# A change to a kernel

A Trainium2 kernel in Tile. Each change is traced through the code before it is run; then its result is given, and at the end why.

## The reference

~~~python
import jax, jax.numpy as jnp
from jax import lax
import numpy as np
D_MODEL = 1024
BATCH = 1
SEQ = 1024
DEPTH = 1
POOL_WIDTH = 512
POOL_WINDOWS = (2, 4, 8, 16)
N_POOL_GROUPS = len(POOL_WINDOWS)
POOL_GROUP = POOL_WIDTH // N_POOL_GROUPS
N_Q_HEADS = 8
N_KV_HEADS = 2
HEAD_DIM = 64
Q_GROUP = N_Q_HEADS // N_KV_HEADS
Q_WIDTH = N_Q_HEADS * HEAD_DIM
KV_WIDTH = N_KV_HEADS * HEAD_DIM
WINDOW = 128
BLOCK = 128
N_BRANCHES = 2
IN_WIDTH = POOL_WIDTH + Q_WIDTH + 2 * KV_WIDTH + N_BRANCHES * D_MODEL
D_FF = ((8 * D_MODEL + 3 * 256 - 1) // (3 * 256)) * 256
EPS = 1e-6
kernel_name = "hybrid_pool_swa_gated_encoder"
def rms_norm(x, gain):
    xf = x.astype(jnp.float32)
    y = xf * lax.rsqrt(jnp.mean(xf * xf, axis=-1, keepdims=True) + EPS)
    return (y * gain.astype(jnp.float32)).astype(x.dtype)
def alibi_slopes():
    h = jnp.arange(1, N_Q_HEADS + 1, dtype=jnp.float32)
    return jnp.exp2(-8.0 * h / N_Q_HEADS)
def multiscale_pool(z, w_group, scale):
    B, S, _ = z.shape
    zf = z.astype(jnp.float32)
    cs = jnp.pad(jnp.cumsum(zf, axis=1), ((0, 0), (1, 0), (0, 0)))
    t = jnp.arange(S)
    outs = []
    for g, w in enumerate(POOL_WINDOWS):
        sl = slice(g * POOL_GROUP, (g + 1) * POOL_GROUP)
        lo = jnp.clip(t - w // 2, 0, S)
        hi = jnp.clip(t + w // 2, 0, S)
        csg = cs[..., sl]
        count = (hi - lo).astype(jnp.float32)[None, :, None]
        mean = (csg[:, hi] - csg[:, lo]) / count
        outs.append(mean - zf[..., sl])
    d = jnp.stack(outs, axis=2).astype(z.dtype)
    y = jnp.einsum("bsgc,gcd->bsgd", d, w_group).reshape(B, S, POOL_WIDTH)
    return y * scale
def band_blocks(t, nb):
    B = t.shape[0]
    t = jnp.pad(t, ((0, 0), (BLOCK, BLOCK), (0, 0), (0, 0)))
    t = t.reshape(B, nb + 2, BLOCK, N_KV_HEADS, HEAD_DIM)
    return jnp.concatenate([t[:, :-2], t[:, 1:-1], t[:, 2:]], axis=2)
def windowed_gqa(q, k, v, sink):
    B, S, _ = q.shape
    nb = S // BLOCK
    qb = (q * (HEAD_DIM ** -0.5)).reshape(B, nb, BLOCK, N_KV_HEADS, Q_GROUP, HEAD_DIM)
    kb = band_blocks(k.reshape(B, S, N_KV_HEADS, HEAD_DIM), nb)
    vb = band_blocks(v.reshape(B, S, N_KV_HEADS, HEAD_DIM), nb)
    scores = jnp.einsum("bnqhgd,bnkhd->bnhgqk", qb, kb).astype(jnp.float32)
    a = jnp.arange(BLOCK)[:, None]
    c = jnp.arange(3 * BLOCK)[None, :]
    absdist = jnp.abs(a - c + BLOCK)
    kpos = (jnp.arange(nb)[:, None] - 1) * BLOCK + jnp.arange(3 * BLOCK)[None, :]
    kvalid = (kpos >= 0) & (kpos < S)
    mask = (absdist <= WINDOW)[None, :, :] & kvalid[:, None, :]
    slopes = alibi_slopes().reshape(N_KV_HEADS, Q_GROUP)[:, :, None, None]
    scores = scores - slopes * absdist.astype(jnp.float32)
    scores = jnp.where(mask[None, :, None, None, :, :], scores, -jnp.inf)
    sink_l = sink.astype(jnp.float32).reshape(N_KV_HEADS, Q_GROUP)[:, :, None, None]
    m = jnp.maximum(jnp.max(scores, axis=-1, keepdims=True), sink_l)
    p = jnp.exp(scores - m)
    denom = jnp.sum(p, axis=-1, keepdims=True) + jnp.exp(sink_l - m)
    p = (p / denom).astype(v.dtype)
    out = jnp.einsum("bnhgqk,bnkhd->bnqhgd", p, vb)
    return out.reshape(B, S, Q_WIDTH)
def setup_inputs(seed: int = 0) -> dict:
    key = jax.random.key(seed)
    ks = jax.random.split(key, 16)
    f32 = jnp.float32
    def dense(k, shape, fan_in):
        return jax.random.normal(k, shape, f32) * (fan_in ** -0.5)
    def gain(k, shape):
        return 1.0 + 0.05 * jax.random.normal(k, shape, f32)
    return {
        "x": jax.random.normal(ks[0], (BATCH, SEQ, D_MODEL), f32),
        "norm_mix": gain(ks[1], (DEPTH, D_MODEL)),
        "w_in": dense(ks[2], (DEPTH, D_MODEL, IN_WIDTH), D_MODEL),
        "w_pool_group": dense(ks[3], (DEPTH, N_POOL_GROUPS, POOL_GROUP, POOL_GROUP), POOL_GROUP),
        "pool_scale": gain(ks[4], (DEPTH, POOL_WIDTH)),
        "sink": 0.5 * jax.random.normal(ks[5], (DEPTH, N_Q_HEADS), f32),
        "w_pool_branch": dense(ks[6], (DEPTH, POOL_WIDTH, D_MODEL), POOL_WIDTH),
        "w_attn_branch": dense(ks[7], (DEPTH, Q_WIDTH, D_MODEL), Q_WIDTH),
        "w_out": dense(ks[8], (DEPTH, D_MODEL, D_MODEL), D_MODEL),
        "norm_ffn": gain(ks[9], (DEPTH, D_MODEL)),
        "w_ffn_gate": dense(ks[10], (DEPTH, D_MODEL, D_FF), D_MODEL),
        "w_ffn_up": dense(ks[11], (DEPTH, D_MODEL, D_FF), D_MODEL),
        "w_ffn_down": dense(ks[12], (DEPTH, D_FF, D_MODEL), D_FF),
        "norm_final": gain(ks[13], (D_MODEL,)),
    }
def reference(x, norm_mix, w_in, w_pool_group, pool_scale, sink, w_pool_branch,
              w_attn_branch, w_out, norm_ffn, w_ffn_gate, w_ffn_up, w_ffn_down, norm_final):
    splits = [POOL_WIDTH,
              POOL_WIDTH + Q_WIDTH,
              POOL_WIDTH + Q_WIDTH + KV_WIDTH,
              POOL_WIDTH + Q_WIDTH + 2 * KV_WIDTH,
              POOL_WIDTH + Q_WIDTH + 2 * KV_WIDTH + D_MODEL]
    h = x
    for l in range(DEPTH):
        u = rms_norm(h, norm_mix[l])
        proj = u @ w_in[l]
        z_pool, q, k, v, g_pool, g_attn = jnp.split(proj, splits, axis=-1)
        y_pool = multiscale_pool(z_pool, w_pool_group[l], pool_scale[l]) @ w_pool_branch[l]
        y_attn = windowed_gqa(q, k, v, sink[l]) @ w_attn_branch[l]
        merged = jax.nn.sigmoid(g_pool) * y_pool + jax.nn.sigmoid(g_attn) * y_attn
        h = h + merged @ w_out[l]
        u = rms_norm(h, norm_ffn[l])
        h = h + (jax.nn.silu(u @ w_ffn_gate[l]) * (u @ w_ffn_up[l])) @ w_ffn_down[l]
    return rms_norm(h, norm_final)
_drawn_inputs = setup_inputs
def setup_inputs(seed=0):
    import zlib
    import numpy as np
    out = dict(_drawn_inputs(seed))
    spreads = {}
    factors = {'sink': 8.0}
    for name, (base, spread) in spreads.items():
        noise = np.random.default_rng([zlib.crc32(name.encode()), seed]).standard_normal(out[name].shape)
        drawn = base * np.exp(spread * noise) if base else spread * noise
        out[name] = __import__('jax').numpy.asarray(drawn.astype(out[name].dtype))
    for name, factor in factors.items():
        out[name] = (out[name] * factor).astype(out[name].dtype)
    return out
~~~

## The kernel

This version passes the check below. Parts that the changes do not touch are left out, as marked.

~~~python
# ... lines 1 to 4 stand in the diff
from concourse.masks import make_identity
from concourse._compat import with_exitstack
F32 = mybir.dt.float32
F32R = mybir.dt.float32r
I32 = mybir.dt.int32
AF = mybir.ActivationFunctionType
ALU = mybir.AluOpType
P = 128
S = 1024
D = 1024
KT = D // P
NT = S // P
HALF = 512
POOL_WINDOWS = (2, 4, 8, 16)
NH = 8
HD = 64
FF = 2816
NF = FF // P
EPS = 1e-6
# ... lines 24 to 28 left out
PAD = 8
SPILL = 14
TAIL = 4
STEPS = (0, 0, 1, 1, 1, 1, 1, 1, 1, 1, 2, 2, 1, 1, 2, 2, 2, 2, 2)
# ... lines 33 to 38 stand in the diff
                   w_attn_branch, w_out, norm_ffn, w_ffn_gate, w_ffn_up, w_ffn_down, norm_final, out):
    nc = tc.nc
    x, out = x[0], out[0]
    w_in, w_out = w_in[0], w_out[0]
    w_pb, w_ab = w_pool_branch[0], w_attn_branch[0]
    w_g, w_u, w_d = w_ffn_gate[0], w_ffn_up[0], w_ffn_down[0]
    const = ctx.enter_context(tc.tile_pool(name="const", bufs=1))
    wpool = ctx.enter_context(tc.tile_pool(name="wpool", bufs=1))
    psum = ctx.enter_context(tc.tile_pool(name="psum", bufs=8, space=bass.MemoryType.PSUM))
    dram = ctx.enter_context(tc.tile_pool(name="dram", bufs=1, space=bass.MemoryType.DRAM))
    h_dram = dram.tile([S, D], F32, name="h_dram")
# ... lines 50 to 53 left out
    p_dram = dram.tile([512, S], F32, name="p_dram")
    def bank(name="b"):
        return psum.tile([P, 512], F32, tag="b", name=name)
    def as32(t):
        return t.bitcast(F32)
    def split(src, hi, lo, scale=None, eng=None):
        if scale is None:
            ins = nc.scalar.copy(out=hi, in_=src)
            (eng or nc.vector).tensor_tensor(out=lo, in0=src, in1=as32(hi), op=ALU.subtract)
        else:
            ins = nc.scalar.activation(out=hi, in_=src, func=AF.Copy, scale=scale)
            nc.vector.scalar_tensor_tensor(out=lo, in0=src, scalar=scale, in1=as32(hi),
                                           op0=ALU.mult, op1=ALU.subtract)
        return ins.ins
    specs, ready = [], []
    state = {"used": 0}
    def raw_tile():
        return wpool.tile([P, 1024], F32, tag="raw", bufs=4, name="raw")
    def load_cols(w, k0, c0, width=256):
        raw = raw_tile()[:, :4 * width].rearrange("p (k c) -> p k c", c=width)
        nc.sync.dma_start(out=raw, in_=w[k0 * P:(k0 + 4) * P, c0:c0 + width].rearrange("(k p) c -> p k c", p=P))
        return raw
    def split_chunk(src, eng=None):
        hi = wpool.tile([P, 512], F32R, tag="whi", bufs=4, name="whi")
        lo = wpool.tile([P, 512], F32R, tag="wlo", bufs=4, name="wlo")
        if len(src.shape) == 3:
            split(src, hi.rearrange("p (k c) -> p k c", c=P), lo.rearrange("p (k c) -> p k c", c=P), eng=eng)
        else:
            split(src, hi, lo, eng=eng)
        return hi, lo
    def ahead(n):
        for _ in range(n):
            if len(ready) < len(specs):
                ready.append(specs[len(ready)]())
    def weights():
        i = state["used"]
        if i == len(ready):
            ahead(1)
        state["used"] = i + 1
        got, ready[i] = ready[i], None
        return got
    ORDER = ("P1", "P2", "P5", "P6", "P7", "P3", "P4")
    A_OF = {"P1": "A11", "P2": "A12", "P3": "S4", "P4": "A22", "P5": "S1", "P6": "S2", "P7": "S3"}
# ... lines 97 to 104 left out
        (b11, b12), (b21, b22) = blocks[unit]
# ... lines 106 to 121 left out
    def queue_products(sequence, columns, kinds, eng_of=lambda unit: None):
        for unit, prod in sequence:
            specs.append(lambda unit=unit, prod=prod: block_weights(
                *columns(unit), unit, prod, kinds.get(unit, "whole"), eng_of(unit)))
    psb, sb = {}, {}
    def product(unit, prod, combos, tile_of, dest, result, cols=slice(0, HALF), w=None):
        wh, wl = w or weights()
        key = (unit, BANK[prod])
        opening = prod not in ("P2", "P3", "P4")
        if opening and key not in psb:
            psb[key] = bank(BANK[prod])
        ps = psb[key][:, cols]
        hi, lo = combos[A_OF[prod]]
# ... lines 135 to 139 left out
        add = dict(op=ALU.add)
        if prod == "P1":
            if (unit, "s1") not in sb:
                sb[unit, "s1"] = tile_of("s1", unit)
# ... lines 144 to 151 left out
            nc.vector.tensor_tensor(out=sb[unit, "s1"], in0=ps, in1=sb[unit, "s1"], **add)
        elif prod == "P7":
            t = tile_of("t3", unit)
            nc.vector.tensor_tensor(out=t, in0=ps, in1=sb[unit, "s1"], **add)
# ... lines 156 to 160 left out
            nc.vector.tensor_tensor(out=out, in0=ps, in1=sb[unit, "s1"], **add)
# ... lines 162 to 164 left out
            nc.vector.tensor_tensor(out=out, in0=ps, in1=sb[unit, "s1"], **add)
            result(unit, 1, 0, out)
    def mm3(ps, wh, wl, xh, xl, first, last):
        nc.tensor.matmul(ps, wh, xh, start=first, stop=False)
        nc.tensor.matmul(ps, wh, xl, start=False, stop=False)
        nc.tensor.matmul(ps, wl, xh, start=False, stop=last)
# ... lines 171 to 173 left out
    mhalf = const.tile([P, 1], F32, name="mhalf")
# ... lines 175 to 179 left out
    nsink = const.tile([P, NH], F32, name="nsink")
    psc = const.tile([P, 4], F32, name="psc")
    def rstd_of(ssq, pool):
        ms = pool.tile([P, 1], F32, tag="ms", bufs=2, name="ms")
        nc.vector.tensor_scalar(out=ms, in0=ssq, scalar1=1.0 / D, scalar2=EPS, op0=ALU.mult, op1=ALU.add)
        rstd = pool.tile([P, 1], F32, tag="rstd", bufs=2, name="rstd")
        nc.gpsimd.tensor_tensor(out=rstd, in0=ms, in1=mhalf, op=ALU.pow)
        return rstd
# ... lines 188 to 194 left out
    def half_of(half):
        return slice(half * HALF, (half + 1) * HALF)
# ... lines 197 to 199 left out
    deferred = ["q23", ("g", 6), ("g", 7)]
    kinds = {u: "early" for u in early_units}
    kinds.update({u: "deferred" for u in deferred})
    sequence = [(u, p) for i in range(2) for p in ORDER[:2] for u in early_units[2 * i:2 * i + 2]]
    sequence += [(u, p) for p in ORDER[2:] for u in early_units[:2]]
    sequence += [(u, p) for u in early_units[2:] for p in ORDER[2:]]
# ... lines 206 to 212 stand in the diff
    combos = {}
    a1 = [big.tile([P, 8, HALF], F32R, tag="big", name="a1") for _ in range(2)]
    for i, name in enumerate(("A11", "A12")):
        combos[name] = tuple(t[:, 4 * i:4 * i + 4] for t in a1)
# ... lines 217 to 224 stand in the diff
    vv = {}
    def in_dest(unit, row, col):
        if unit in ("z01", "z23"):
            g = 2 * (unit == "z23") + col
            return zt[g][:, PAD + row * HALF:PAD + (row + 1) * HALF]
        return None
    def in_result(unit, row, col, src):
        sl = half_of(row)
# ... lines 233 to 239 stand in the diff
                nc.scalar.copy(out=in_dest(unit, 0, 0), in_=src)
        elif unit == "q23":
            out = src
            if (row, col) == (0, 0):
                out = in_tile("c11", unit)
                nc.scalar.copy(out=out, in_=src)
# ... lines 246 to 260 left out
    def use_v(row, src):
        ps = bank("vtp")
        for i in range(4):
            nc.tensor.transpose(out=ps[:, i * P:(i + 1) * P], in_=src[:, i * P:(i + 1) * P], identity=ident)
        pv = ps.rearrange("p (b g d) -> p b g d", b=4, g=2)
# ... lines 266 to 275 left out
    def in_product(unit, prod, **kw):
        product(unit, prod, combos, in_tile, in_dest, in_result, **kw)
    xin = tc.alloc_tile_pool(name="xin", bufs=1)
    xts = []
    def load_x(t):
        xt = xin.tile([P, D], F32, tag="xt", bufs=3, name="xt")
# ... lines 282 to 287 left out
    def block_columns(t, u):
        ts = slice((t % 4) * P, (t % 4 + 1) * P)
# ... lines 290 to 300 left out
        u1, u2 = u[:, half_of(0)], u[:, half_of(1)]
# ... lines 302 to 316 left out
        xt = xts[t]
        junk = xin.tile([P, D], F32, tag="junk", bufs=1, name="junk")
        ssq = xin.tile([P, 1], F32, tag="ssq", bufs=2, name="ssq")
# ... lines 320 to 327 left out
        rstd = rstd_of(ssq, xin)
# ... lines 329 to 351 left out
    later.append(tc.alloc_tile_pool(name="st2", bufs=1, side="right"))
# ... lines 353 to 383 left out
    def windows(g):
# ... lines 385 to 393 left out
        lo = PAD - win // 2
# ... lines 395 to 411 left out
        for half in range(2):
            yield
            sl = half_of(half)
            ps = bank("gm")
            mm3(ps, wg_hi[:, g], wg_lo[:, g], d_hi[:, sl], d_lo[:, sl], True, True)
            p = zp.tile([P, HALF], F32, tag="p", bufs=2, name="p")
            nc.scalar.activation(out=p, in_=ps, func=AF.Copy, scale=psc[:, g:g + 1])
# ... lines 419 to 425 stand in the diff
            z_tile(2 * (unit == "z23"))
            z_tile(2 * (unit == "z23") + 1)
        if jobs and next(jobs[0], "end") == "end":
            jobs.pop(0)
        if prod == "P1" and unit == "kv":
# ... lines 431 to 436 left out
            for g in range(2):
                kkh[g] = att.tile([P, S], F32R, tag="kkh", bufs=2, name="kkh")
                kkl[g] = att.tile([P, S], F32R, tag="kkl", bufs=2, name="kkl")
            for h in range(4):
                qq[h] = att.tile([P, S], F32R, tag="qq", bufs=4, name="qq")
        in_product(unit, prod)
        ahead(1)
# ... lines 444 to 453 stand in the diff
            def chunk(j, s, box=box):
                if s == 0:
                    box["r"] = load_cols(w, 0, j * P)
                return split_chunk(box["r"][:, :, s * P:(s + 1) * P], nc.gpsimd)
            for s in range(2):
                specs.append(lambda j=j, s=s, chunk=chunk: chunk(j, s))
    queue_maps(w_pb)
# ... lines 461 to 466 stand in the diff
    def load_branch(src, hi, lo, halves_=(0, 1)):
        for h in halves_:
            for t in (0, 2):
                raw = raw_tile().rearrange("p (t q) -> p t q", t=2)
                nc.sync.dma_start(out=raw, in_=src[t * P:(t + 2) * P, half_of(h)].rearrange("(t p) q -> p t q", p=P))
                split(raw, hi[:, t:t + 2, half_of(h)], lo[:, t:t + 2, half_of(h)])
    def load_gate(pool, j, half):
        gt = pool.tile([P, HALF], F32, tag="sg", bufs=4, name="sg")
        nc.sync.dma_start(out=gt, in_=g_dram[j * P:(j + 1) * P, half_of(half)])
        return gt
    def branch(w, hi, lo, sl):
        ps = bank("br")
        for k in range(4):
# ... lines 480 to 487 stand in the diff
        for i in range(2):
            qq[4 + 2 * h + i] = (att2 if h == 0 else att).tile([P, S], F32R, tag="qq", bufs=2 if h == 0 else 4,
                                                             name="qq")
        for half in range(2):
            use_q(2 + h, half_of(half), raw[:, half_of(half)])
    sm = tc.alloc_tile_pool(name="sm", bufs=1)
    def bias_of(g):
        bias = sm.tile([P, 4, 3 * P], F32, tag="bias", bufs=2, name="bias")
        for i in range(4):
            nc.vector.scalar_tensor_tensor(out=bias[:, i], in0=dist, scalar=-(2.0 ** -(4 * g + i + 1)), in1=far,
                                           op0=ALU.mult, op1=ALU.add)
        return bias
    def scores(g, n, bias):
        j0, j1 = max(0, n - 1), min(NT - 1, n + 1)
        nj = j1 - j0 + 1
        W, c0 = nj * P, (j0 - n + 1) * P
        keys = slice(j0 * P, j0 * P + W)
        s = sm.tile([P, 4, 3 * P], F32, tag="s", bufs=3, name="s")
        mx = sm.tile([P, 4], F32, tag="mx", bufs=3, name="mx")
        for i in range(4):
            ps = bank("sc")
            q = qq[4 * g + i][:, n * P:(n + 1) * P]
            nc.tensor.matmul(ps[:, :W], q, kkh[g][:, keys], start=True, stop=False)
            nc.tensor.matmul(ps[:, :W], q, kkl[g][:, keys], start=False, stop=True)
            nc.vector.tensor_tensor_reduce(out=s[:, i, :W], in0=ps[:, :W], in1=bias[:, i, c0:c0 + W], scale=1.0,
# ... lines 513 to 525 stand in the diff
        for i in range(4):
            (nc.gpsimd if i in POOL_HEADS else nc.vector).tensor_scalar(
                out=s[:, i, :W], in0=s[:, i, :W], scalar1=den[:, i:i + 1], scalar2=None, op0=ALU.mult)
        return g, n, j0, nj, s
    def probs(unit):
        g, n, j0, nj, s = unit
        pt = []
        for jj in range(nj):
            ps = bank("pt")
# ... lines 535 to 542 stand in the diff
    def values(unit, pt):
        g, n, j0, nj, s = unit
        ps = bank("pv")
        for jj in range(nj):
# ... lines 547 to 555 stand in the diff
            nc.vector.tensor_tensor(out=at[o * HD:(o + 1) * HD], in0=a[:, :, o], in1=b[:, :, o], op=ALU.add)
        nc.sync.dma_start(
            out=a_dram[2 * g * P:(2 * g + 2) * P, n * P:(n + 1) * P].rearrange("(t p) q -> p t q", p=P), in_=at)
    units = [(g, n) for g in range(2) for n in range(NT)]
    pool_steps = [(0, j, half) for j in range(KT) for half in range(2)]
    pool_steps += [(1, j, half) for half in range(2) for j in range(KT)]
    held, brs = {}, []
    def branch_step():
        b, j, half = pool_steps.pop(0)
        sl = half_of(half)
        if b == 0:
            if half == 0:
                held["w"] = weights()
            pool, hi, lo = pp, p_hi, p_lo
            if not merged:
                merged.extend(big.tile([P, KT, HALF], F32, tag="big", name="merged") for _ in range(2))
        else:
            if not brs:
                pp.release()
                brs.append(tc.alloc_tile_pool(name="br", bufs=1, side="right"))
# ... lines 576 to 579 left out
            pool, hi, lo = brs
        gt = load_gate(pool, b * KT + j, half)
        ps = branch(held["w"], hi, lo, sl)
        if b == 0:
            nc.vector.tensor_tensor(out=merged[half][:, j], in0=ps, in1=gt, op=ALU.mult)
        else:
            nc.vector.tensor_tensor(out=gt, in0=ps, in1=gt, op=ALU.mult)
            nc.gpsimd.tensor_tensor(out=merged[half][:, j], in0=merged[half][:, j], in1=gt, op=ALU.add)
        if b == 1 or half == 1:
            ahead(1)
# ... lines 590 to 683 stand in the diff
    f_seq = [(m_, j, p) for j in range(EARLY) for p in ORDER[:2] for m_ in range(2)]
# ... lines 685 to 692 stand in the diff
            a11, a12, a21, a22 = (merged[r][:, 4 * i + k] for r in range(2) for i in range(2))
            s = a22
            if name == "S1":
                nc.vector.tensor_tensor(out=s, in0=a21, in1=s, op=ALU.add)
            elif name == "S2":
                nc.gpsimd.tensor_tensor(out=s, in0=s, in1=a11, op=ALU.subtract)
            elif name == "S3":
                s = a21
                nc.vector.tensor_tensor(out=s, in0=a11, in1=s, op=ALU.subtract)
            elif name == "S4":
                nc.gpsimd.tensor_tensor(out=s, in0=a12, in1=s, op=ALU.subtract)
            split(s, hi, lo)
# ... lines 705 to 757 stand in the diff
    kept = {}
    sig = {}
    early_tiles = {tag: early.tile([P, HALF], F32, name=tag) for tag in ("s1g", "s1u")}
    late_pools = []
    def ff_tile(tag, unit):
        if tag == "c11":
            return in_tile(tag, unit)
        tag += "gu"[unit[1]]
        if not late_pools:
# ... lines 767 to 775 stand in the diff
        late_pools.extend((second, tc.alloc_tile_pool(name="ff", bufs=1)))
    def ff_result(unit, row, col, src):
        m_, j = unit[1:]
        f = 2 * j + col
        if m_ == 0:
            out = ff_tile("c11", unit) if (row, col) == (0, 0) else src
# ... lines 782 to 785 left out
        if f >= SPILL:
            i = (f - SPILL) // 4
            if i not in kept:
                kept[i] = big.tile([P, 4, S], F32, tag="big", name="act")
            nc.vector.tensor_tensor(out=kept[i][:, (f - SPILL) % 4, half_of(row)], in0=src, in1=g, op=ALU.mult)
        else:
# ... lines 792 to 798 stand in the diff
            u_block("A22")
            u_block("S1")
            made |= set(("A22", "S1"))
        if name not in made:
            u_block(name)
# ... lines 804 to 810 stand in the diff
        if (unit, prod) == f_seq[-1]:
            specs.append(down[0])
    late_pools[1].release()
    late_pools[0].release()
    first.release()
    early.release()
    spilled = tc.alloc_tile_pool(name="spilled", bufs=1, side="right")
    for f in [12, 10] + list(range(0, 10, 2)):
# ... lines 819 to 821 left out
        if f == 10:
            load_down(0, 0, 8, "P1")
            load_down(0, 0, 10, "P1")
    gain3 = const.tile([P, D], F32, tag="gain", bufs=1, name="gain_fin")
    nc.scalar.dma_start(out=gain3, in_=norm_final.rearrange("(o d) -> o d", o=1).partition_broadcast(P))
    dn = tc.alloc_tile_pool(name="dn", bufs=1)
# ... lines 828 to 844 stand in the diff
        nc.vector.scalar_tensor_tensor(out=o[t][:, cs], in0=o[t][:, cs], scalar=rstd, in1=gain3[:, cs],
                                       op0=ALU.mult, op1=ALU.mult)
        nc.gpsimd.dma_start(out=out[t * P:(t + 1) * P, cs], in_=o[t][:, cs])
# ... lines 848 to 854 stand in the diff
        elif prod == "P5":
            add_to(4 + t, 1, ps)
# ... lines 857 to 863 stand in the diff
        elif prod == "P6":
            nc.vector.tensor_tensor(out=s1[t], in0=ps, in1=s1[t], op=ALU.add)
# ... lines 866 to 912 stand in the diff
_INS = ["x", "norm_mix", "w_in", "w_pool_group", "pool_scale", "sink", "w_pool_branch", "w_attn_branch", "w_out",
        "norm_ffn", "w_ffn_gate", "w_ffn_up", "w_ffn_down", "norm_final"]
_OUTS = [((1, S, D), "float32")]
def kernel(**inputs):
    import numpy as _np
# ... lines 918 to 923 left out
    for name in _INS:
        a = _np.ascontiguousarray(inputs[name])
        arrays[f"in_{name}_dram"] = a
        args.append(nc.dram_tensor(f"in_{name}_dram", a.shape, _mybir.dt.from_np(a.dtype), kind="ExternalInput").ap())
    for i, (shape, dtype) in enumerate(_OUTS):
        dt = _mybir.dt.from_np(_np.dtype(dtype))
        args.append(nc.dram_tensor(f"out_{i}_dram", shape, dt, kind="ExternalOutput").ap())
# ... lines 931 to 933 left out
    got = tuple(r.results[0][f"out_{i}_dram"] for i in range(len(_OUTS)))
    return got[0]
~~~

## The check

Each version is built for the chip and then run in the instruction-level simulator with its race detector on. The run must end, and the outputs must be finite and agree with the reference within bounds. A version can fail by a data race, a semaphore race, a deadlock, NaN or inf, wrong values, a read of memory that it has not written, or a refusal by the build. The simulator fills memory that was never written with NaN and refuses most reads of bytes that still belong to an earlier tile. Tile gives a tile its slot at its first write; tiles of one tag take their slots in the order in which the code first writes them, while other ready work may be reordered; a deadlock over slots is found when the kernel is built.

## Change 1, to the kernel above

~~~diff
--- before.py
+++ after.py
@@ -1,4 +1,4 @@
-from contextlib import ExitStack
+from contextlib import ExitStack, contextmanager
 import concourse.bass as bass
 import concourse.tile as tile
 from concourse import mybir
@@ -33,6 +33,10 @@
 LAG = 3
 P_AT = 1
 BIAS_AT = 5
+U2_BUFS = 2
+F_POOL = 1
+LO_POOL = (0, 1)
+LAST = (2, 0, 1)
 POOL_HEADS = (2, 3)
 @with_exitstack
 def encoder_kernel(ctx, tc, x, norm_mix, w_in, w_pool_group, pool_scale, sink, w_pool_branch,
@@ -206,7 +210,7 @@
     for u in ("z01", "z23", ("g", 4), ("g", 5), "kv", "q01"):
         sequence += [(u, p) for p in ORDER]
     sequence += [(u, p) for u in deferred for p in ORDER if p != "P2"]
-    sequence += [(u, "P2") for u in deferred]
+    sequence += [(u, "P2") for u in deferred[1:] + deferred[:1]]
     queue_products(sequence, lambda u: (w_in, UNITS[u]), kinds)
     big = tc.alloc_tile_pool(name="big", bufs=2, side="right")
     u_rest = tc.alloc_tile_pool(name="u_rest", bufs=1, side="right")
@@ -217,8 +221,10 @@
     for name in ("S1", "S2", "S3", "S4", "A22"):
         combos[name] = tuple(u_rest.tile([P, 4, HALF], F32R, name="%s_%s" % (name, p)) for p in ("hi", "lo"))
     st = tc.alloc_tile_pool(name="st", bufs=1, side="right")
-    later = []
+    later, smp_pool, sigmoids = [], [], []
     def in_tile(tag, unit):
+        if tag == "c11" and smp_pool:
+            return smp_pool[0].tile([P, HALF], F32, tag="ptl", bufs=3, name="c11")
         pool = const if tag == "c11" else st if tag == "s1" else later[0]
         return pool.tile([P, HALF], F32, tag=tag, bufs={"s1": 4, "c11": 1}.get(tag, 2), name=tag)
     zt, qq, kkh, kkl = {}, {}, {}, {}
@@ -233,7 +239,7 @@
         if unit[0] == "g":
             j = 2 * unit[1] + col
             out = in_tile("c11", unit) if (row, col) == (0, 0) else src
-            nc.scalar.activation(out=out, in_=src, func=AF.Sigmoid)
+            sigmoids.append(nc.scalar.activation(out=out, in_=src, func=AF.Sigmoid).ins)
             nc.sync.dma_start(out=g_dram[j * P:(j + 1) * P, sl], in_=out)
         elif unit in ("z01", "z23"):
             if (row, col) == (0, 0):
@@ -419,7 +425,8 @@
             nc.gpsimd.dma_start(out=p_dram[g * P:(g + 1) * P, sl], in_=p)
     att = None
     jobs = []
-    for i, (unit, prod) in enumerate(sequence):
+    last = sequence[-len(deferred):]
+    for i, (unit, prod) in enumerate(sequence[:-len(deferred)]):
         if i < NT:
             continue
         if prod == "P1" and unit in ("z01", "z23"):
@@ -444,10 +451,9 @@
         for g, after in enumerate((("z01", "P4"), ("z01", "P4"), ("z23", "P4"), ("z23", "P4"))):
             if (unit, prod) == after:
                 jobs.append(windows(g))
-        if (unit, prod) == sequence[-len(deferred) - 1]:
-            later[0].release()
-            st.release()
-            u_rest.release()
+    later[0].release()
+    st.release()
+    u_rest.release()
     def queue_maps(w):
         for j in range(0, KT, 2):
             box = {}
@@ -461,6 +467,7 @@
     for _ in range(2):
         queue_maps(w_ab)
     pp = tc.alloc_tile_pool(name="pp", bufs=1, side="right")
+    p_hi, p_lo = [pp.tile([P, 4, S], F32R, name=n) for n in ("p_hi", "p_lo")]
     merged = []
     def halves(pool, names):
         return [pool.tile([P, 4, S], F32R, name=n) for n in names]
@@ -480,8 +487,16 @@
             c = slice(k * P, (k + 1) * P)
             mm3(ps, w[0][:, c], w[1][:, c], hi[:, k, sl], lo[:, k, sl], k == 0, k == 3)
         return ps
-    p_hi, p_lo = halves(pp, ("p_hi", "p_lo"))
+    smp = tc.alloc_tile_pool(name="smp", bufs=1)
+    smp_pool.append(smp)
     att2 = tc.alloc_tile_pool(name="att2", bufs=1)
+    marks = []
+    @contextmanager
+    def behind(i, which=(0, 1)):
+        with ExitStack() as stack:
+            for w in which:
+                stack.enter_context(tc.issue_after(marks[i][w]))
+            yield
     def load_q(h):
         raw = raw_tile()
         nc.sync.dma_start(out=raw, in_=q_dram[h * P:(h + 1) * P, :])
@@ -513,13 +528,17 @@
                                            scalar=NEG, op0=ALU.add, op1=ALU.max, accum_out=mx[:, i:i + 1])
         hs = slice(4 * g, 4 * g + 4)
         negm = sm.tile([P, 4], F32, tag="negm", bufs=3, name="negm")
-        nc.vector.scalar_tensor_tensor(out=negm, in0=mx, scalar=-1.0, in1=nsink[:, hs], op0=ALU.mult, op1=ALU.min)
+        ins = nc.vector.scalar_tensor_tensor(out=negm, in0=mx, scalar=-1.0, in1=nsink[:, hs], op0=ALU.mult,
+                                             op1=ALU.min)
+        marks.append([ins.ins])
         se = sm.tile([P, 4], F32, tag="se", bufs=3, name="se")
         nc.vector.tensor_tensor(out=se, in0=negm, in1=sink_b[:, hs], op=ALU.add)
         den = sm.tile([P, 4], F32, tag="den", bufs=3, name="den")
         for i in range(4):
-            nc.scalar.activation(out=s[:, i, :W], in_=s[:, i, :W], func=AF.Exp, bias=negm[:, i:i + 1],
-                                 accum_out=den[:, i:i + 1])
+            with tc.issue_after(sigmoids[-1]):
+                ins = nc.scalar.activation(out=s[:, i, :W], in_=s[:, i, :W], func=AF.Exp, bias=negm[:, i:i + 1],
+                                           accum_out=den[:, i:i + 1])
+        marks[-1].append(ins.ins)
         nc.scalar.activation(out=se, in_=se, func=AF.Exp)
         nc.vector.tensor_tensor(out=den, in0=den, in1=se, op=ALU.add)
         nc.vector.reciprocal(out=den, in_=den)
@@ -535,8 +554,8 @@
             for i in range(4):
                 nc.tensor.transpose(out=ps[:, i * P:(i + 1) * P], in_=s[:, i, jj * P:(jj + 1) * P],
                                     identity=ident)
-            hi = sm.tile([P, 512], F32R, tag="pth", bufs=3, name="pth")
-            lo = sm.tile([P, 512], F32R, tag="ptl", bufs=3, name="ptl")
+            hi = smp.tile([P, 512], F32R, tag="pth", bufs=3, name="pth")
+            lo = smp.tile([P, 512], F32R, tag="ptl", bufs=3, name="ptl")
             split(ps, hi, lo)
             pt.append((hi, lo))
         return pt
@@ -547,9 +566,9 @@
             v = vv[0][:, j0 + jj, g].rearrange("p a d -> p (a d)")
             nc.tensor.matmul(ps, v, pt[jj][0], start=jj == 0, stop=False)
             nc.tensor.matmul(ps, v, pt[jj][1], start=False, stop=jj == nj - 1)
-        low = in_tile("c11", None)[:HD]
+        low = const.tile([P, HALF], F32, tag="c11", bufs=1, name="low")[:HD]
         nc.scalar.copy(out=low, in_=ps[HD:])
-        at = sm.tile([P, 2, P], F32, tag="at", bufs=2, name="at")
+        at = smp.tile([P, 2, P], F32, tag="at", bufs=2, name="at")
         a = ps[:HD].rearrange("p (t b q) -> p t b q", t=2, b=2)
         b = low.rearrange("p (t b q) -> p t b q", t=2, b=2)
         for o in range(2):
@@ -590,94 +609,202 @@
     scored, valued, biases = [], [], []
     for i in range(len(units) + LAG):
         if i == P_AT:
-            load_branch(p_dram, p_hi, p_lo)
+            with behind(P_AT - 1, (0,)):
+                load_branch(p_dram, p_hi, p_lo)
         if len(scored) >= LAG or (scored and i >= len(units)):
             u = scored.pop(0)
             valued.append((u, probs(u)))
         if len(valued) > 1 or (valued and i >= len(units)):
             values(*valued.pop(0))
+        for _ in range(LAST[i] if i < len(LAST) else 0):
+            in_product(*last.pop(0))
+            ahead(1)
         for _ in range(STEPS[i]):
             branch_step()
         if i < len(units):
             g, n = units[i]
-            if i in (0, BIAS_AT):
-                biases.append(bias_of(len(biases)))
+            if i == 0:
+                biases.append(bias_of(0))
+            elif i == BIAS_AT:
+                with behind(i - 2):
+                    biases.append(bias_of(1))
             if i in (4, 8):
-                load_q(i // 4 - 1)
+                with behind(i - 1):
+                    load_q(i // 4 - 1)
             scored.append(scores(g, n, biases[g]))
     while valued:
         values(*valued.pop(0))
     sm.release()
     att2.release()
+    smp_pool.clear()
+    smp.release()
     att.release()
+    def operands_of(w, rows, nk, a_block, pool, w_eng=None, beside=None):
+        raws = {}
+        def load(i, c, k, prod):
+            n = min(2, nk - k)
+            f = rows[i][k]
+            raws[i, c, prod, k] = raw_tile().rearrange("p (f c) -> p f c", f=2)
+            nc.sync.dma_start(out=raws[i, c, prod, k][:, :n],
+                              in_=w[f * P:(f + n) * P, half_of(c)].rearrange("(f p) c -> p f c", p=P))
+        def block(i, c, k, prod):
+            if k % 2 == 0 and (i, c, prod, k) not in raws:
+                load(i, c, k, prod)
+            return raws[i, c, prod, k - k % 2][:, k % 2]
+        def operands(prod, k):
+            (a11, a21), (a12, a22) = [[a_block(i, r, k) for r in range(2)] for i in range(2)]
+            sub = ALU.subtract
+            if prod == "P1":
+                a, b = a11, block(0, 0, k, prod)
+            elif prod == "P5":
+                a = pool[0].tile([P, HALF], F32, tag="sum", bufs=2, name="sum")
+                nc.vector.tensor_tensor(out=a, in0=a21, in1=a22, op=ALU.add)
+                b, b11 = block(0, 1, k, prod), block(0, 0, k, prod)
+                nc.gpsimd.tensor_tensor(out=b, in0=b, in1=b11, op=sub)
+            elif prod == "P2":
+                a, b = a12, block(1, 0, k, prod)
+            elif prod == "P7":
+                a, b = a21, a11
+                nc.vector.tensor_tensor(out=a21, in0=a11, in1=a21, op=sub)
+                b22, b12 = block(1, 1, k, prod), block(0, 1, k, prod)
+                nc.gpsimd.tensor_tensor(out=b, in0=b22, in1=b12, op=sub)
+            elif prod == "P6":
+                a, b = a21, a11
+                nc.vector.tensor_tensor(out=a, in0=a22, in1=a, op=sub)
+                nc.gpsimd.tensor_tensor(out=b, in0=b, in1=block(0, 0, k, prod), op=ALU.add)
+            elif prod == "P4":
+                a, b = a22, block(1, 0, k, prod)
+                nc.gpsimd.tensor_tensor(out=b, in0=b, in1=a11, op=sub)
+            else:
+                a, b = a12, block(1, 1, k, prod)
+                nc.vector.tensor_tensor(out=a, in0=a12, in1=a21, op=sub)
+            if not pool:
+                return split_chunk(b) + split_chunk(a)
+            ah = pool[0].tile([P, HALF], F32R, tag="ah", bufs=4, name="ah")
+            al = pool[0].tile([P, HALF], F32R, tag="al", bufs=4, name="al")
+            ins = split(a, ah, al)
+            if beside is not None:
+                beside(prod, k, ins)
+            return split_chunk(b, w_eng and w_eng(prod, k)) + (ah, al)
+        return load, operands
+    def block_products(order, shared, nk, tails, done, after=lambda prod, t: None):
+        groups = {}
+        for prod in order:
+            opening = prod not in shared
+            ps = groups[prod] = [bank("dn%d" % t) for t in range(4)] if opening else groups[shared[prod]]
+            def accumulate(k, t, got):
+                wh, wl, ah, al = got
+                ts = slice(t * P, (t + 1) * P)
+                for e, (at, wt) in enumerate(((ah, wh), (ah, wl), (al, wh))):
+                    nc.tensor.matmul(ps[t], at[:, ts], wt, start=opening and k == 0 and e == 0,
+                                     stop=k == nk - 1 and e == 2, skip_group_check=not opening)
+            late = tails.get(prod, 1)
+            for k in range(nk - late):
+                got = weights()
+                for t in range(4):
+                    accumulate(k, t, got)
+                ahead(1)
+            tail = [weights() for _ in range(late)]
+            for t in range(4):
+                for i in range(late):
+                    accumulate(nk - late + i, t, tail[i])
+                if prod in tails:
+                    done(prod, t, ps[t])
+                    after(prod, t)
+            ahead(late)
+            if prod not in tails:
+                for t in range(4):
+                    done(prod, t, ps[t])
     first = tc.alloc_tile_pool(name="first", bufs=1)
     combos = {}
     for name in ("A11", "A12"):
         combos[name] = tuple(first.tile([P, 4, HALF], F32R, name="%s_%s" % (name, s)) for s in ("hi", "lo"))
-    wo_a = tc.alloc_tile_pool(name="wo_a", bufs=1)
-    WO_A = 2
-    wo = [tuple(wo_a.tile([P, D], F32R, name="wo%d_%s" % (k, s)) for s in ("hi", "lo")) for k in range(WO_A)]
-    def prep_wo(k):
-        raw = raw_tile()
-        nc.sync.dma_start(out=raw, in_=w_out[k * P:(k + 1) * P, :])
-        split(raw, *wo[k])
+    op = tc.alloc_tile_pool(name="op", bufs=1)
     gain2 = const.tile([P, D], F32, tag="gain", bufs=1, name="gain_ffn")
     nc.scalar.dma_start(out=gain2, in_=norm_ffn[0:1, :].partition_broadcast(P))
-    def split_merged(t, parts=1):
-        mh = wo_a.tile([P, KT, P], F32R, tag="mh", bufs=2, name="mh")
-        ml = wo_a.tile([P, KT, P], F32R, tag="ml", bufs=2, name="ml")
-        for i in range(parts):
-            ks = slice(i * KT // parts, (i + 1) * KT // parts)
-            split(merged[t // 4][:, ks, (t % 4) * P:(t % 4 + 1) * P], mh[:, ks], ml[:, ks])
-        return mh, ml
+    WO_POOL = {"P1": 4, "P2": 4, "P5": 1, "P7": 1, "P6": 1, "P3": 4, "P4": 2}
+    WO_ORDER = ("P1", "P2", "P5", "P7", "P6", "P3", "P4")
+    NO = KT // 2
+    _, wo_operands = operands_of(w_out, (range(NO), range(NO, KT)), NO,
+                                 lambda i, r, k: merged[r][:, NO * i + k], [op],
+                                 lambda prod, k: nc.vector if WO_POOL[prod] <= k else nc.gpsimd)
+    for prod in WO_ORDER:
+        for k in range(NO):
+            specs.append(lambda prod=prod, k=k: wo_operands(prod, k))
     while pool_steps:
-        if len(pool_steps) in (4, 2):
-            prep_wo(2 - len(pool_steps) // 2)
         branch_step()
-    m = split_merged(0, 2)
     brs[0].release()
     early = tc.alloc_tile_pool(name="early", bufs=1, side="right")
-    op = tc.alloc_tile_pool(name="op", bufs=1)
-    wo += [tuple(op.tile([P, D], F32R, name="wo%d_%s" % (k, s)) for s in ("hi", "lo")) for k in range(WO_A, KT)]
-    def load_x2(t):
-        xt = op.tile([P, D], F32, tag="xt", bufs=2, name="xt2")
-        nc.sync.dma_start(out=xt, in_=x[t * P:(t + 1) * P, :])
-        return xt
-    def finish(u2, t):
+    ot = tc.alloc_tile_pool(name="ot", bufs=1)
+    o = []
+    for t in range(NT):
+        o.append(ot.tile([P, D], F32, tag="o", bufs=NT, name="o"))
+        nc.sync.dma_start(out=o[t], in_=x[t * P:(t + 1) * P, :])
+    p1 = [op.tile([P, HALF], F32, name="p1_%d" % t) for t in range(4)]
+    ssq = ot.tile([P, 2, NT], F32, name="ssq2")
+    pend = []
+    def add_to(t, c, src, eng=None):
+        (eng or nc.vector).tensor_tensor(out=o[t][:, half_of(c)], in0=src, in1=o[t][:, half_of(c)], op=ALU.add)
+    def square(t, c, pool):
+        junk = pool.tile([P, HALF], F32, tag="junk", bufs=1, name="junk")
+        nc.scalar.activation(out=junk, in_=o[t][:, half_of(c)], func=AF.Square, scale=D ** -0.5,
+                             accum_out=ssq[:, c, t:t + 1])
+    def rstd_row(t, pool):
+        ms = pool.tile([P, 1], F32, tag="ms", bufs=4, name="ms")
+        nc.vector.scalar_tensor_tensor(out=ms, in0=ssq[:, 0, t:t + 1], scalar=EPS, in1=ssq[:, 1, t:t + 1],
+                                       op0=ALU.add, op1=ALU.add)
+        rstd = pool.tile([P, 1], F32, tag="rstd", bufs=4, name="rstd")
+        nc.gpsimd.tensor_tensor(out=rstd, in0=ms, in1=mhalf, op=ALU.pow)
+        return rstd
+    def second_norm(t):
+        nc.sync.dma_start(out=h_dram[t * P:(t + 1) * P, :], in_=o[t])
+        rstd = rstd_row(t, ot)
+        u2 = ot.tile([P, D], F32, tag="u2", bufs=U2_BUFS, name="u2")
+        nc.vector.scalar_tensor_tensor(out=u2, in0=o[t], scalar=rstd, in1=gain2, op0=ALU.mult, op1=ALU.mult)
+        pend.append((u2, t))
+    def finish():
+        u2, t = pend.pop(0)
         ts = slice((t % 4) * P, (t % 4 + 1) * P)
         def emit(b, pv):
-            nc.scalar.copy(out=merged[t // 4][:, 4 * b:4 * b + 4, ts], in_=pv)
+            m = merged[t // 4][:, 4 * b:4 * b + 4, ts]
+            nc.scalar.copy(out=m, in_=pv)
             if t < 4:
                 hi, lo = combos["A1%d" % (b + 1)]
-                split(pv, hi[:, :, ts], lo[:, :, ts])
+                if LO_POOL[b]:
+                    split(m, hi[:, :, ts], lo[:, :, ts], eng=nc.gpsimd)
+                else:
+                    split(pv, hi[:, :, ts], lo[:, :, ts])
         transposed(u2, emit)
-    xt = load_x2(0)
-    for k in range(WO_A, KT):
-        prep_wo(k)
-    pend = None
-    for t in range(NT):
-        (mh, ml), hx = m, xt
-        if t + 1 < NT:
-            xt = load_x2(t + 1)
-            m = split_merged(t + 1)
-        ps = [bank("wo0"), bank("wo1")]
-        for k in range(KT):
-            wh, wl = wo[k]
-            for i, (mt, wt) in enumerate(((mh, wh), (mh, wl), (ml, wh))):
-                for n in range(2):
-                    nc.tensor.matmul(ps[n], mt[:, k], wt[:, half_of(n)],
-                                     start=k == 0 and i == 0, stop=k == KT - 1 and i == 2)
-        for n in range(2):
-            nc.vector.tensor_tensor(out=hx[:, half_of(n)], in0=ps[n], in1=hx[:, half_of(n)], op=ALU.add)
-        nc.gpsimd.dma_start(out=h_dram[t * P:(t + 1) * P, :], in_=hx)
-        u2 = op.tile([P, D], F32, tag="u2", bufs=2, name="u2")
-        ssq = op.tile([P, 1], F32, tag="ssq", bufs=2, name="ssq2")
-        nc.scalar.activation(out=u2, in_=hx, func=AF.Square, accum_out=ssq)
-        rstd = rstd_of(ssq, op)
-        nc.vector.scalar_tensor_tensor(out=u2, in0=hx, scalar=rstd, in1=gain2, op0=ALU.mult, op1=ALU.mult)
-        if pend is not None:
-            finish(*pend)
-        pend = (u2, t)
+    def wo_done(prod, t, ps):
+        if prod == "P1":
+            nc.scalar.copy(out=p1[t], in_=ps)
+        elif prod == "P2":
+            add_to(t, 0, ps)
+            square(t, 0, ot)
+        elif prod == "P5":
+            add_to(4 + t, 1, ps)
+            add_to(t, 1, ps)
+        elif prod == "P7":
+            add_to(4 + t, 1, ps)
+        elif prod == "P6":
+            nc.vector.tensor_tensor(out=p1[t], in0=ps, in1=p1[t], op=ALU.add)
+            add_to(t, 1, p1[t])
+            add_to(4 + t, 0, p1[t])
+            add_to(4 + t, 1, p1[t], nc.gpsimd)
+            square(4 + t, 1, ot)
+        elif prod == "P3":
+            add_to(t, 1, ps)
+            square(t, 1, ot)
+        else:
+            add_to(4 + t, 0, ps)
+            square(4 + t, 0, ot)
+    def wo_after(prod, t):
+        if prod == "P4":
+            finish()
+            if t + U2_BUFS < NT // 2:
+                second_norm(t + U2_BUFS)
+        elif t < U2_BUFS:
+            second_norm(t)
     EARLY = 2
     FU = [(m_, j) for j in range(NF // 2) for m_ in range(2)]
     f_kinds = {("f",) + u: "early" for u in FU[:2 * EARLY]}
@@ -685,8 +812,11 @@
     f_seq += [(m_, 0, p) for p in ORDER[2:] for m_ in range(2)]
     f_seq += [(m_, j, p) for j in range(1, NF // 2) for m_ in range(2) for p in ORDER[2 if j < EARLY else 0:]]
     f_seq = [(("f", m_, j), p) for m_, j, p in f_seq]
-    queue_products(f_seq, lambda u: ((w_g, w_u)[u[1]], 2 * u[2] * P), f_kinds)
-    ahead(3)
+    queue_products(f_seq, lambda u: ((w_g, w_u)[u[1]], 2 * u[2] * P), f_kinds,
+                   lambda u: nc.gpsimd if u in f_kinds and F_POOL else None)
+    block_products(WO_ORDER, {"P2": "P1", "P4": "P7"}, NO, {"P3": 2, "P4": 4}, wo_done, wo_after)
+    for t in range(U2_BUFS):
+        second_norm(4 + t)
     def u_block(name):
         for k in range(4):
             hi, lo = (t[:, k] for t in combos[name])
@@ -705,53 +835,13 @@
     DN_ORDER = ("P1", "P5", "P2", "P7", "P6", "P4", "P3")
     NK = NF // 2
     ROWS = (list(range(SPILL, NF)) + list(range(NK + 1, SPILL)) + [NK], list(range(NK)))
-    acts, dn_pool, raws, down, o = {}, [], {}, [], []
-    def load_down(i, c, k, prod):
-        n = min(2, NK - k)
-        f = ROWS[i][k]
-        raws[i, c, prod, k] = raw_tile().rearrange("p (f c) -> p f c", f=2)
-        nc.sync.dma_start(out=raws[i, c, prod, k][:, :n],
-                          in_=w_d[f * P:(f + n) * P, half_of(c)].rearrange("(f p) c -> p f c", p=P))
-    def down_weights(i, c, k, prod):
-        if k % 2 == 0 and (i, c, prod, k) not in raws:
-            load_down(i, c, k, prod)
-        return raws[i, c, prod, k - k % 2][:, k % 2]
-    def down_operands(prod, k):
-        (a11, a21), (a12, a22) = [[acts[ROWS[i][k]][:, half_of(r)] for r in range(2)] for i in range(2)]
-        sub = ALU.subtract
-        if prod == "P1":
-            a, b = a11, down_weights(0, 0, k, prod)
-        elif prod == "P5":
-            a = dn_pool[0].tile([P, HALF], F32, tag="s1", bufs=2, name="dn_s1")
-            nc.vector.tensor_tensor(out=a, in0=a21, in1=a22, op=ALU.add)
-            b, b11 = down_weights(0, 1, k, prod), down_weights(0, 0, k, prod)
-            nc.gpsimd.tensor_tensor(out=b, in0=b, in1=b11, op=sub)
-        elif prod == "P2":
-            a, b = a12, down_weights(1, 0, k, prod)
-        elif prod == "P7":
-            a, b = a21, a11
-            nc.vector.tensor_tensor(out=a21, in0=a11, in1=a21, op=sub)
-            b22, b12 = down_weights(1, 1, k, prod), down_weights(0, 1, k, prod)
-            nc.gpsimd.tensor_tensor(out=b, in0=b22, in1=b12, op=sub)
-        elif prod == "P6":
-            a, b = a21, a11
-            nc.vector.tensor_tensor(out=a, in0=a22, in1=a, op=sub)
-            nc.gpsimd.tensor_tensor(out=b, in0=b, in1=down_weights(0, 0, k, prod), op=ALU.add)
-        elif prod == "P4":
-            a, b = a22, down_weights(1, 0, k, prod)
-            nc.gpsimd.tensor_tensor(out=b, in0=b, in1=a11, op=sub)
-        else:
-            a, b = a12, down_weights(1, 1, k, prod)
-            nc.vector.tensor_tensor(out=a, in0=a12, in1=a21, op=sub)
-        if prod == "P1" and k < 2:
-            return split_chunk(b) + split_chunk(a)
-        ah = dn_pool[0].tile([P, HALF], F32R, tag="ah", bufs=4, name="ah")
-        al = dn_pool[0].tile([P, HALF], F32R, tag="al", bufs=4, name="al")
-        ins = split(a, ah, al)
+    acts, dn_pool, down = {}, [], []
+    def load_h(prod, k, ins):
         if prod == "P5" and 2 <= k < 2 + NT:
             with tc.issue_after(ins):
                 nc.scalar.dma_start(out=o[k - 2], in_=h_dram[(k - 2) * P:(k - 1) * P, :])
-        return split_chunk(b) + (ah, al)
+    load_down, down_operands = operands_of(w_d, ROWS, NK, lambda i, r, k: acts[ROWS[i][k]][:, half_of(r)], dn_pool,
+                                           beside=load_h)
     for prod in DN_ORDER:
         for k in range(NK):
             down.append(lambda prod=prod, k=k: down_operands(prod, k))
@@ -767,9 +857,8 @@
             return early_tiles[tag]
         return late_pools[1].tile([P, HALF], F32, tag=tag, bufs=1 if tag[-1] == "u" else 2, name=tag)
     def open_late():
-        finish(*pend)
+        ot.release()
         op.release()
-        wo_a.release()
         second = tc.alloc_tile_pool(name="second", bufs=1)
         for name in ("S1", "S2", "S3", "S4", "A22"):
             combos[name] = tuple(second.tile([P, 4, HALF], F32R, name="%s_%s" % (name, s)) for s in ("hi", "lo"))
@@ -792,7 +881,11 @@
             nc.vector.tensor_tensor(out=g, in0=src, in1=g, op=ALU.mult)
             nc.gpsimd.dma_start(out=act_dram[f * P:(f + 1) * P, half_of(row)], in_=g)
     made = set(("A11", "A12"))
-    for unit, prod in f_seq:
+    for i, (unit, prod) in enumerate(f_seq):
+        if i < NT // 2:
+            finish()
+            if i + U2_BUFS < NT // 2:
+                second_norm(NT // 2 + i + U2_BUFS)
         name = A_OF[prod]
         if unit[2] == 1 and not late_pools:
             open_late()
@@ -804,7 +897,7 @@
             made.add(name)
         product(unit, prod, combos, ff_tile, lambda *_: None, ff_result)
         ahead(1)
-        if len(ready) == len(specs) and not raws:
+        if len(ready) == len(specs) and not acts:
             acts.update({SPILL + f: kept[f // 4][:, f % 4] for f in range(NF - SPILL)})
             for k in range(0, 8, 2):
                 load_down(0, 0, k, "P1")
@@ -828,17 +921,10 @@
     dn_pool.append(dn)
     specs += down[1:]
     ahead(2)
-    o += [dn.tile([P, D], F32, tag="o", bufs=NT, name="o") for _ in range(NT)]
+    o = [dn.tile([P, D], F32, tag="o", bufs=NT, name="o") for _ in range(NT)]
     ssq = dn.tile([P, 2, NT], F32, name="ssq3")
-    def add_to(t, c, src, eng=None):
-        (eng or nc.vector).tensor_tensor(out=o[t][:, half_of(c)], in0=src, in1=o[t][:, half_of(c)], op=ALU.add)
-    def square(t, c):
-        junk = dn.tile([P, HALF], F32, tag="junk", bufs=1, name="junk3")
-        nc.scalar.activation(out=junk, in_=o[t][:, half_of(c)], func=AF.Square, accum_out=ssq[:, c, t:t + 1])
     def last_norm(t):
-        tot = dn.tile([P, 1], F32, tag="tot", bufs=2, name="tot")
-        nc.vector.tensor_tensor(out=tot, in0=ssq[:, 0, t:t + 1], in1=ssq[:, 1, t:t + 1], op=ALU.add)
-        rstd = rstd_of(tot, dn)
+        rstd = rstd_row(t, dn)
         nc.scalar.activation(out=o[t][:, :HALF], in_=o[t][:, :HALF], func=AF.Copy, scale=rstd)
         nc.sync.dma_start(out=out[t * P:(t + 1) * P, :HALF], in_=o[t][:, :HALF])
         cs = half_of(1)
@@ -848,7 +934,6 @@
     def use_gain(t):
         nc.gpsimd.tensor_tensor(out=o[t][:, :HALF], in0=o[t][:, :HALF], in1=gain3[:, :HALF], op=ALU.mult)
     s1 = [dn.tile([P, HALF], F32, name="p1_%d" % t) for t in range(4)]
-    groups = {}
     def done(prod, t, ps):
         if prod == "P1":
             nc.scalar.copy(out=s1[t], in_=ps)
@@ -857,7 +942,7 @@
             add_to(t, 1, ps)
         elif prod == "P2":
             add_to(t, 0, ps)
-            square(t, 0)
+            square(t, 0, dn)
             use_gain(t)
         elif prod == "P7":
             add_to(4 + t, 1, ps)
@@ -866,47 +951,17 @@
             add_to(t, 1, s1[t], nc.gpsimd)
             add_to(4 + t, 0, s1[t])
             add_to(4 + t, 1, s1[t])
-            square(4 + t, 1)
+            square(4 + t, 1, dn)
         elif prod == "P4":
             add_to(4 + t, 0, ps)
-            square(4 + t, 0)
+            square(4 + t, 0, dn)
             use_gain(4 + t)
             last_norm(4 + t)
         else:
             add_to(t, 1, ps)
-            square(t, 1)
+            square(t, 1, dn)
             last_norm(t)
-    for prod in DN_ORDER:
-        if prod == "P2":
-            ps = groups["P1"]
-        elif prod == "P4":
-            ps = groups["P7"]
-        else:
-            ps = [bank("dn%d" % t) for t in range(4)]
-        groups[prod] = ps
-        opening = prod not in ("P2", "P4")
-        def accumulate(k, t, got):
-            wh, wl, ah, al = got
-            ts = slice(t * P, (t + 1) * P)
-            for e, (at, wt) in enumerate(((ah, wh), (ah, wl), (al, wh))):
-                nc.tensor.matmul(ps[t], at[:, ts], wt, start=opening and k == 0 and e == 0,
-                                 stop=k == NK - 1 and e == 2, skip_group_check=not opening)
-        late = TAIL if prod == "P3" else 1
-        for k in range(NK - late):
-            got = weights()
-            for t in range(4):
-                accumulate(k, t, got)
-            ahead(1)
-        tail = [weights() for _ in range(late)]
-        for t in range(4):
-            for i in range(late):
-                accumulate(NK - late + i, t, tail[i])
-            if prod == "P3":
-                done(prod, t, ps[t])
-        ahead(1)
-        if prod != "P3":
-            for t in range(4):
-                done(prod, t, ps[t])
+    block_products(DN_ORDER, {"P2": "P1", "P4": "P7"}, NK, {"P3": TAIL}, done)
     dn.release()
     spilled.release()
     big.release()
~~~

### Trace

1. Hunks, in order.
- Imports and constants: `contextmanager`, `U2_BUFS`, `F_POOL`, `LO_POOL`, `LAST`.
- Deferred "P2" order becomes g6, g7, q23.
- `in_tile("c11")` may come from `smp` tag "ptl" (3 slots). Sigmoid instructions are recorded.
- The projection loop stops three products early; `later[0]`, `st` and `u_rest` are released after it.
- `p_hi`/`p_lo` are made earlier. `smp` takes "pth", "ptl" and "at" from `sm`; `behind` and `marks` are added.
- Attention: `issue_after` edges, and the last three products at i = 0, 0, 2.
- `operands_of` and `block_products` are generalised from the down projection; the w_out product becomes seven block products, with pools `op` and `ot`.
- `finish`, `second_norm`, `square` and `rstd_row` are new or reshaped. The F loop calls `finish` at i = 0..3. The down code is moved onto the helpers.

2. Shortened loop. Does anything lost with the last three trips matter? The release formerly fired at `sequence[-len(deferred) - 1]`, which is now the last trip, so it stays in the same place. The deferred P2 products already ran after that release. They read `A12`, held in `a1` of `big`, not in `u_rest`. Window jobs start no later than ("z23","P4"); 28 products of g4, g5, kv and q01 and 18 deferred ones follow. The number of hidden yields is left out, but the last three trips likely come after all windows.

3. Weight order. `weights()` hands out specs in order: g6, g7, q23 P2, then the maps. At i=0 two `in_product` calls run, with `STEPS[0]` 0. At i=2 the third runs before `branch_step`, whose first `held["w"] = weights()` therefore gets the first map. `merged` takes the two "big" slots in that same `branch_step`, after the last read of `A12`. No slot cycle.

4. Does `load_q` read q_dram too soon? The q23 P2 comes at i=2, `load_q(0)` at i=4. The code order is write then read, on a tracked DRAM tile. The last blocks of the gates of g6 and g7 are written at i=0; their rows are read in the b=1 steps.

5. "ptl" slots: three c11 writes at i = 0, 0, 2, then the first `probs` at i=3. The gate tiles leave by DMA and the q23 copy goes to its consumer, so slots come back without needing `probs`. After `smp_pool.clear()` c11 is again in const. `low` uses the const tag with its old shape.

6. Could the NoSync edges close a cycle? Exp goes behind `sigmoids[-1]`; by `scores` at i=0 both g6 and g7 have been traced. `behind(0,(0,))` at i=1 uses `marks[0]`, made at i=0; `behind(3)` at i=4 and 5 and `behind(7)` at i=8 also point backwards. Slots: `load_branch` raw tiles are held until `negm` of unit 0, which needs banks, `qq`, `kkh` and bias, not raw. `load_q(0)` waits for the exps of unit 3; these need an "s" slot freed by the transposes of unit 0, again no raw. No cycle. The handles use `.ins`, the form `split` already returns to `issue_after`.

7. Algebra of `operands`, new order P1, P2, P5, P7, P6, P3, P4. P1 uses a11, P2 a12, P5 a21+a22 and b12−b11. P7 sets a21 = a11−a21 and a11 = b22−b12. P6 sets a21 = a22−a21 = S2 and a11 += b11 = T2. P3 sets a12 = a12−S2 with b22; P4 uses a22 and b21−T2. P3 touches a12 and a21, P4 a22 and a11, so swapping them is safe; P2 reads a12 before P3 alters it.

8. Sums in `wo_done`: C11 = P1+P2 in one bank; C12 = P5 + (P1+P6) + P3; C21 = (P1+P6) + P7+P4; C22 = P5 + P7 + (P1+P6). All seven are right. Squares come after each last addition: (t,0) at P2, (4+t,1) at P6, (t,1) at P3, (4+t,0) at P4. `scale=D ** -0.5` makes the two sums a mean, and `rstd_row` adds EPS once.

9. Does an early spec read unfinished `merged`? The last b=1 steps trace w_out specs ahead. P1 at k reads `merged[0][:, k]`, half 0, finished by the first eight b=1 steps, while `ahead` runs with a small lead (four whi slots) during half 1. Even a lead past four gives P2, which is also half 0. Closed.

10. PSUM banks: P1 holds four and P2 reuses them; P5 takes four; P7 four; P6 four; P3 needs four while P7's still await P4. A strict ring would give P3 the banks of P7 and hang. Slots come from a free pool, however. The passing sequence also shows it: q23's P1 bank stays open through g6 and g7, each with several openings. P6's banks are free after `wo_done`. During P4, P3's four banks serve the `finish` transposes. The Trainium skill's PSUM page states that a matmul without `first_mm` adds where the bit is set: P4 and P2 add onto their own full banks, whose bits P7 and P1 set, with no other group there.

11. P4 tail: `late` = 4, so `range(0)` does nothing and four `weights()` are held, against 4 slots of whi, wlo, ah and al. All P4 reads of `merged` are traced before `finish()` overwrites it.

12. `pend`: P3 pushes t=0,1; P4 pops 0, pushes 2; pops 1, pushes 3; pops 2 and 3. Then 4 and 5 are pushed; F trip 0 pops 4, pushes 6; trip 1 pops 5, pushes 7; trips 2 and 3 pop 6 and 7. u2 never exceeds two live tiles. The first four f_seq entries have j=0, so `open_late` at i=4 releases `ot` and `op` after the last `finish`. Combos A11 and A12 are filled by t=0..3 before F starts.

13. Engine rules: GpSimd gets `split(m, ...)` from SBUF, not `pv`; `add_to(..., nc.gpsimd)` takes `p1`; raw weights are SBUF. The Trainium skill's PSUM page bars GpSimd from PSUM, and none of these touch it. The hidden `block_weights` receives the engine for F; its source is loaded weights.

14. Space at w_out: first 32 KiB, op 28, ot about 43, big 32, early 4, wpool 32, const about 7: about 178, under 208. `smp` only moves bytes out of `sm`.

15. Down code: `dn_pool` empty selects the split_chunk pair, otherwise ah/al; either is legal for k=0,1. `o` and `ssq` are rebound before any down `done`, and `load_h` uses `o` at P5, later. `not acts` replaces `not raws` and fires once, since `acts` is filled there.

16. Forecast: no fault found. The riskiest new access is P3's four banks while P7's are open, closed by P6's `done` reads freeing four slots before P3 writes. Remaining doubt lies in left-out lines (`block_weights`, `transposed`) and in slot order around the early F weights.

Verdict before the run: it passes the check (chance of passing: 83 in 100).

### Result

The version passed the check.

## Why change 1 passed

A near version gave wrong values:

~~~text
output 0 (1, 1024, 1024): relative error 2.084e-01 (under 2e-2 is asked for); farthest at (0, 684, 618): 2.3165018558502197 for 1.1837939023971558
~~~

From that version to this one (the hunks that bear on the fault; 8 others are left out):

~~~diff
--- before.py
+++ after.py
@@ -34,5 +34,8 @@
 P_AT = 1
 BIAS_AT = 5
-LAST = (2, 0, 1) + 13 * (0,)
+U2_BUFS = 2
+F_POOL = 1
+LO_POOL = (0, 1)
+LAST = (2, 0, 1)
 POOL_HEADS = (2, 3)
 @with_exitstack
@@ -614,4 +617,7 @@
         if len(valued) > 1 or (valued and i >= len(units)):
             values(*valued.pop(0))
+        for _ in range(LAST[i] if i < len(LAST) else 0):
+            in_product(*last.pop(0))
+            ahead(1)
         for _ in range(STEPS[i]):
             branch_step()
@@ -623,7 +629,4 @@
                 with behind(i - 2):
                     biases.append(bias_of(1))
-            for _ in range(LAST[i]):
-                in_product(*last.pop(0))
-                ahead(1)
             if i in (4, 8):
                 with behind(i - 1):
~~~

It could most easily have broken in the weight queue. The code decides this: `weights()` ignores who asks and returns the next spec in queue order. The three deferred "P2" specs stand before those of `queue_maps(w_pb)`. The loop `in_product(*last.pop(0))` stands before `for _ in range(STEPS[i])`, so at i=2 the q23 product takes its own weights and `held["w"] = weights()` then takes the first map.

The near version ran the same products inside `if i < len(units)`, after the branch steps. `STEPS[0]` and `STEPS[1]` are 0, so g6 and g7 were right. At i=2, `STEPS[2]` is 1: `branch_step` took the q23 "P2" weights as the map for j=0, and the q23 product took the w_pb map. The map is a `split_chunk` pair of [P, 512]; the lines of `block_weights` are left out, but its pair evidently fits both uses, since nothing was refused and the values stayed finite.

The held pair serves j=0 for both halves, so the pool branch's first 128 columns are wrong in every row, and w_out spreads them. The message's farthest point, row 684, lies in the second half. "P2" enters only C11 (rows 0–511), so the wrong pool block likely produced that point. The message names no operand; the other differing lines printed here only set constants, and the 8 left-out hunks cannot be judged.

The trace in hindsight. Step 3 decided it: it checks that q23's product precedes the first `held["w"]`. One detail there is false: "`merged` takes the two "big" slots in that same `branch_step`". A slot comes at first write; `merged[1]` is first written for half 1, at i=3. Step 16 ranked PSUM banks as riskiest; the near failure was the queue order of step 3. Steps 2 (yield count), 9 (lead of `ahead`, b=1 weights), 14 (const size) and 16 (`block_weights`, `transposed`) rested on left-out lines. The pass settles bank order and space for this build and simulator run; the chip was not run.

To carry over. When a change moves consumers of a shared first-in queue of prepared weights, list the queue order and the consuming order trip by trip. Equal tile shapes let a swap pass silently as finite wrong values.
